# A change to a kernel

A Trainium2 kernel in Tile. Each change is traced through the code before it is run; then its result is given, and at the end why.

## The inputs

From the reference program:

~~~python
D_MODEL = 1024
BATCH = 1
SEQ = 2048
DEPTH = 1
HEAD_DIM = 64
HEADS_PER_GROUP = 8
DILATION_GROUPS = ((128, 1), (512, 4), (2048, 16))
N_GROUPS = len(DILATION_GROUPS)
ATTN_QKV_WIDTH = N_GROUPS * HEADS_PER_GROUP * HEAD_DIM
ATTN_OUT_WIDTH = HEADS_PER_GROUP * HEAD_DIM
BAND_BLOCK = 128
ROPE_THETA = 10000.0
LRU_WIDTH = 1024
LRU_BLOCKS = 16
LRU_BLOCK_WIDTH = LRU_WIDTH // LRU_BLOCKS
CONV_WIDTH = 4
LRU_C = 8.0
N_BRANCHES = 2
SPLIT_SIZES = (ATTN_QKV_WIDTH, ATTN_QKV_WIDTH, ATTN_QKV_WIDTH, ATTN_OUT_WIDTH,
               LRU_WIDTH, LRU_WIDTH, N_BRANCHES * D_MODEL)
IN_WIDTH = sum(SPLIT_SIZES)
SPLIT_POINTS = [int(v) for v in np.cumsum(SPLIT_SIZES)[:-1]]
DEEPNORM_ALPHA = (2.0 * DEPTH) ** 0.25
DEEPNORM_BETA = (8.0 * DEPTH) ** -0.25
LN_EPS = 1e-5
NEG_INF = -1e30
kernel_name = "hybrid_dilated_attn_rglru_deepnorm"
~~~

The reference program's inputs, by name, type and shape:

~~~text
x: float32 [1, 2048, 1024]
w_in: float32 [1, 1024, 9216]
b_in: float32 [1, 9216]
conv_w: float32 [1, 4, 1024]
conv_b: float32 [1, 1024]
lru_wr: float32 [1, 16, 64, 64]
lru_br: float32 [1, 1024]
lru_wi: float32 [1, 16, 64, 64]
lru_bi: float32 [1, 1024]
lru_lambda: float32 [1, 1024]
w_attn_proj: float32 [1, 512, 1024]
w_lru_proj: float32 [1, 1024, 1024]
w_out: float32 [1, 1024, 1024]
b_out: float32 [1, 1024]
ln_gain: float32 [1, 1024]
ln_bias: float32 [1, 1024]
~~~

## The kernel

This version passes the check below. Parts that the changes do not touch are left out, as marked.

~~~python
from contextlib import ExitStack
import concourse.bass as bass
import concourse.tile as tile
from concourse import mybir
from concourse.masks import make_identity
from concourse._compat import with_exitstack
F32 = mybir.dt.float32
F32R = mybir.dt.float32r
AF = mybir.ActivationFunctionType
ALU = mybir.AluOpType
PSUM = bass.MemoryType.PSUM
DRAM = bass.MemoryType.DRAM
P = 128
S = 2048
D = 1024
KT = 8
NCH = 4
CH = 512
HP = 4
NEG = 1e30
ALPHA = 2.0 ** 0.25
EPS = 1e-5
FT_Q, FT_K, FT_V = 0, 12, 24
FT_GA, FT_U, FT_GL, FT_MA, FT_MB = 36, 40, 48, 56, 64
@with_exitstack
def hybrid_block_kernel(ctx: ExitStack, tc: tile.TileContext, a: dict, out: bass.AP):
    nc = tc.nc
    sp, act, dve, pool, pe = nc.sync, nc.scalar, nc.vector, nc.gpsimd, nc.tensor
    def flat(t):
# ... lines 30 to 41 stand in the diff
    wo_scr = [dram.tile([P, D], F32, name=f"wo_scr{k}") for k in range(8)]
    u_scr = [dram.tile([P, CH], F32, name=f"u_scr{i}") for i in range(8)]
    cst = ctx.enter_context(tc.tile_pool(name="cst", bufs=1))
    ident = cst.tile([P, P], F32, name="ident")
    make_identity(nc, ident)
    mask = cst.tile([P, 256], F32, name="mask")
    pool.memset(mask, 0.0)
    pool.affine_select(out=mask[:, 0:P], in_=mask[:, 0:P], pattern=[[1, P]],
                       compare_op=ALU.is_ge, fill=NEG, base=0, channel_multiplier=-1)
    pool.affine_select(out=mask[:, P:256], in_=mask[:, P:256], pattern=[[-1, P]],
                       compare_op=ALU.is_ge, fill=NEG, base=0, channel_multiplier=1)
    b72 = cst.tile([P, 72], F32, name="b72")
    act.dma_start(b72, a["b_in"])
    bh = cst.tile([P, 72], F32, name="bh")
# ... lines 56 to 60 left out
    X = ctx.enter_context(tc.tile_pool(name="X", bufs=1))
    def big(slot, shape, dt, name):
        return (Y if slot[0] == "Y" else Z if slot[0] == "Z" else X).tile(shape, dt, name=name, tag=slot)
    now = {"n": 0}
    late, pe_late = [], []
    def later(lag, fn):
        late.append((now["n"] + lag, fn))
    def pe_later(lag, fn):
        pe_late.append((now["n"] + lag, fn))
    def run(queue):
        due = [x for x in queue if x[0] <= now["n"]]
        queue[:] = [x for x in queue if x[0] > now["n"]]
        for _, fn in due:
            fn()
    E = mybir.EngineType
    ctx.enter_context(tc.manual_schedule(engines={E.PE, E.Activation, E.DVE, E.Pool, E.SP}))
    UNIT = {1: "A11", 2: "A12", 3: "S4", 4: "A22", 5: "S1", 6: "S2", 7: "S3"}
    BLK = {1: "B11", 2: "B21", 3: "B22", 4: "T4", 5: "T1", 6: "T2", 7: "T3"}
# ... lines 79 to 81 left out
    stA = ctx.enter_context(ExitStack())
    sl_p = stA.enter_context(tc.tile_pool(name="sl_p", bufs=1))
    ps = stA.enter_context(tc.tile_pool(name="ps", bufs=2, space=PSUM))
# ... lines 85 to 88 left out
    def take(name, dt=F32R):
        if not vacant:
            raise RuntimeError(f"no slot at {now['n']}: {[x[1].name if hasattr(x[1],'name') else x[1] for x in home.values()]} chains {len(chains)}")
        i = vacant.pop(0)
        t = sl_p.tile([P, CH], dt, tag=f"s{i}", name=name)
        home[id(t)] = (i, t)
        return t
    def give(*ts):
        for t in ts:
            vacant.append(home.pop(id(t))[0])
    def give_sent(*ts):
        for t in ts:
            later(2, lambda t=t: give(t))
    lo_vacant = list(range(NL))
    def take_lo(name):
        i = lo_vacant.pop(0)
        return i, sl_p.tile([P, 2, CH], F32R, tag=f"lo{i}", name=name)
# ... lines 106 to 112 left out
    class Ask:
        def __init__(self, lag=1, need=0, keep=3, cond=None, **eng):
            self.lag, self.need, self.cond, self.eng = lag, need and need + keep, cond, eng
    def spend(**eng):
        for k, v in eng.items():
# ... lines 118 to 121 left out
    def run_chains():
        for ch in list(chains):
            while True:
                t, ask, gen, rank = ch
                if now["n"] < t + ask.lag or len(vacant) < ask.need:
# ... lines 127 to 137 left out
    XB = {}
    xr = {}
    def new_block(n):
        XB[n] = big(XSLOT[n], [P, 4, 2, CH], F32R, f"x{n}") if XSLOT[n] != "XA" else \
            sl_p.tile([P, 4, 2, CH], F32R, tag="XA", name=f"x{n}")
    def hi_lo(n, kk, src, eng=dve):
        t = XB[n][:, kk]
        act.activation(t[:, 0], src, AF.Copy)
        eng.tensor_tensor(out=t[:, 1], in0=src, in1=flat(t[:, 0]), op=ALU.subtract)
# ... lines 147 to 153 left out
        eng.tensor_tensor(out=out, in0=in0, in1=in1, op=op)
# ... lines 155 to 165 left out
    def sums(s):
        def add(n, x, y):
            t = raw[s, n] = take(f"{n}_{s}", F32)
            tt(pool if plan[s][0] and n == "S4" else dve, t, raw[s, x], raw[s, y], ALU.add)
        if plan[s][0]:
            add("S1", "A21", "A22")
            spend(DVE=.9)
        add("S2", "S1", "A11")
        add("S4", "S2", "A12")
# ... lines 175 to 178 left out
    def sum3(s):
        t = raw[s, "S3"] = raw.pop((s, "A21"))
        tt(dve, t, t, raw[s, "A11"], ALU.add)
        spend(DVE=.9)
    def prep_w(s, j):
        n = units_of(s)[j]
        r = raw.pop((s, n))
        h = take(f"h{n}_{s}")
        act.activation(h, r, AF.Copy)
        spend(ACT=.66)
        if (s, j // 2) not in LO:
            LO[s, j // 2] = take_lo(f"l{j}_{s}")
        l = LO[s, j // 2][1][:, j % 2]
        if plan[s][2] is None or not plan[s][0]:
            eng = pool if j % 2 == 0 and s not in (0, 1, len(seq)) else dve
            tt(eng, l, r, flat(h), ALU.subtract)
            if eng is pool:
# ... lines 196 to 200 left out
        if plan[s][2] and not plan[s][0] and (j % 2 or j == 6):
            jj = j - j % 2
            t = LO[s, j // 2][1][:, 0:j - jj + 1]
            later(2, lambda: sp.dma_start(wl_scr[plan[s][3]][:, jj:j + 1], flat(t)))
    def load_lo(s, j):
        t = LO[s, j // 2] = take_lo(f"l{j}_{s}")
        n = 1 if j == 6 else 2
        sp.dma_start(flat(t[1][:, 0:n]), wl_scr[plan[s][3]][:, j:j + n])
    def units_of(s):
        return ("A11", "A12", "A21", "A22") if plan[s][2] is None else [UNIT[p] for p in plan[s][2]]
# ... lines 211 to 213 left out
    def qk_chain(rw, f, c):
# ... lines 215 to 217 left out
        nm = f"{f}_{c}"
        yield Ask(need=1)
        sw = take("sw" + nm)
        for b in range(4):
            sp.dma_start(flat(sw)[32 * b:32 * b + 32], flat(rw)[32 * (b ^ 1):32 * (b ^ 1) + 32])
        yield Ask(lag=2, DVE=1.2 if c < 2 else 1.0, POOL=1.7)
        cos, sin = CS[c % 2]
        tt(dve, flat(rw), flat(rw), cos, ALU.mult)
        tt(pool, flat(sw), flat(sw), sin, ALU.mult)
        yield Ask(lag=1, need=1 if g else 0, DVE=1.2 if g else 1.0)
        if g == 0:
            rp = rw
            tt(dve, flat(rp), flat(rw), flat(sw), ALU.add)
            give(sw)
        else:
            rp = take("rp" + nm)
            v, r = "p (j r) -> p j r", 4 if g == 1 else 16
            tt(dve, blocks(flat(rp), g), flat(rw).rearrange(v, r=r), flat(sw).rearrange(v, r=r), ALU.add)
            give(rw, sw)
        if not isq:
            yield Ask()
            sp.dma_start(qk_scr["k", u][:, c * CH:(c + 1) * CH], flat(rp))
            give_sent(rp)
            return
        yield Ask(need=1, ACT=.66, DVE=.9)
        hi = take("hi" + nm)
        act.activation(hi, flat(rp), AF.Copy, scale=0.125)
        dve.scalar_tensor_tensor(out=rp, in0=flat(rp), scalar=0.125, in1=flat(hi), op0=ALU.mult, op1=ALU.subtract)
        yield Ask()
        for t, part in ((hi, "qh"), (rp, "ql")):
            dst = qk_scr[part, u]
            if g == 2:
                sp.dma_start(dst.rearrange("p (r i) -> p r i", r=16)[:, :, 32 * c:32 * c + 32],
                             flat(t).rearrange("p (r i) -> p r i", r=16))
# ... lines 252 to 261 stand in the diff
        st = {}
        def turn():
            tp = st["tp"] = ps.tile([P, 4, P], F32, tag="t", name=f"vtp{f}_{c}", bufs=2)
            for b in range(4):
                pe.transpose(tp[:, b, :], flat(vt)[:, b * P:(b + 1) * P], ident)
            give(vt)
        yield Ask(cond=lambda: tog["n"] < 2)
        tog["n"] += 1
# ... lines 270 to 279 stand in the diff
        yield Ask()
        sp.dma_start(dst, t)
        give_sent(t)
    def mg_chain(y, sgn, f, c, bank=None):
        i = f - FT_MA
        if bank is None:
            yield Ask(lag=0, ACT=.66)
        act.activation(y, y if bank is None else bank, AF.Tanh, scale=0.5 * sgn, bias=bh[:, f:f + 1])
        if now["n"] >= base[NQ - 1]:
            act.dma_start(mg_scr[i * P:(i + 1) * P, c * CH:(c + 1) * CH], y)
            give(y)
            return
        if base[len(seq) - 2] + 3 <= now["n"] < base[len(seq) + 2]:
            act.dma_start(mg_scr[i * P:(i + 1) * P, c * CH:(c + 1) * CH], y)
# ... lines 294 to 299 left out
    def silu_chain(y, sgn, f, c):
        yield Ask(lag=0, ACT=1.32, need=1)
        t = take(f"si{f}_{c}", F32)
        act.activation(t, y, AF.Tanh, scale=0.5 * sgn, bias=bh[:, f:f + 1])
        act.activation(y, y, AF.Identity, scale=0.5 * sgn, bias=bh[:, f:f + 1])
        yield Ask(DVE=.75)
        dve.scalar_tensor_tensor(out=y, in0=t, scalar=1.0, in1=y, op0=ALU.add, op1=ALU.mult)
        give(t)
        cs = slice(c * CH, (c + 1) * CH)
        if f < FT_U:
            i = f - FT_GA
            yield Ask()
            sp.dma_start(ga_scr[i * P:(i + 1) * P, cs], y)
            give_sent(y)
        else:
# ... lines 315 to 319 left out
            sp.dma_start(hb_scr[i * P:(i + 1) * P, cs], y)
            give_sent(y)
    lrn = cst.tile([P, 4, 8], F32, name="lrn")
    ubs = sl_p.tile([P, 8, 5, 5], F32, name="ubs")
    hst = sl_p.tile([P, 8, 2], F32, name="hst")
    ub_free = [sl_p.tile([P, CH + 4], F32, name=f"ub{j}") for j in range(3)]
    GLG, GW = {}, {}
    begun, gated, done = ({i: 0 for i in range(8)} for _ in range(3))
    gate = {"busy": False, "live": 0}
    put_off = (0, 2, 4, 6)
    def lru(i, c, ub):
        nm = f"{i}_{c}"
        f = FT_U + i
        if c == 1 and i in put_off:
            yield Ask(lag=0, need=1, keep=1, cond=lambda: len(ub_free) > 1)
            ub = ub_free.pop(0)
            sp.dma_start(ub[:, 3:3 + CH], u_scr[i])
        bring_gw = c in ((0, 1) if i in put_off else (0, 2))
        if bring_gw:
            yield Ask(lag=0, need=1, keep=1)
            gr = take("gr" + nm, F32)
            sp.dma_start(gr[:, 0:P], a["wr"][i])
            sp.dma_start(gr[:, P:2 * P], a["wi"][i])
        if c == 1 and i in put_off:
            yield Ask(lag=4)
        yield Ask(lag=0, need=1, keep=6, cond=lambda: gate["live"] < 2 and begun[i] == c, ACT=1.3, DVE=2.7)
        gate["live"] += 1
        begun[i] += 1
        v = take("v" + nm, F32)
        act.activation(ub[:, 0:3], ubs[:, i, c, 0:3], AF.Copy)
        act.activation(v, ub[:, 0:CH], AF.Identity, scale=lrn[:, 0, i:i + 1], bias=lr[:, 4, i:i + 1])
        for j in range(1, 4):
            dve.scalar_tensor_tensor(out=v, in0=ub[:, j:j + CH], scalar=lrn[:, j, i:i + 1], in1=v,
                                     op0=ALU.mult, op1=ALU.add)
        act.activation(ubs[:, i, c + 1, 0:3], ub[:, CH:CH + 3], AF.Copy)
        ub_free.append(ub)
        if bring_gw:
            yield Ask(ACT=.4, DVE=.4, lag=2, need=1, keep=1)
            w = GW[i] = take("gw" + nm)
            act.activation(w[:, 0:2 * P], gr[:, 0:2 * P], AF.Copy)
            tt(dve, w[:, 2 * P:], gr[:, 0:2 * P], flat(w[:, 0:2 * P]), ALU.subtract)
            give(gr)
        yield Ask(lag=0, cond=lambda: gated[i] == c)
# ... lines 363 to 367 left out
        yield Ask(lag=2, cond=lambda: not gate["busy"])
# ... lines 369 to 382 left out
        yield Ask(lag=2, need=3, keep=1, ACT=3.3, DVE=.75)
# ... lines 384 to 387 left out
        act.activation(e, tr, AF.Exp, scale=sp2n[:, i:i + 1], bias=sp2n[:, i:i + 1])
        act.activation(e, e, AF.Identity, scale=0.5, bias=half_t)
        act.activation(tr, tr, AF.Tanh, scale=sp2[:, i:i + 1], bias=sp2[:, i:i + 1])
# ... lines 391 to 400 left out
        act.activation(tr, tr, AF.Identity, bias=one_t)
# ... lines 402 to 434 left out
        for p, (kind, f0, f1) in enumerate(seq):
            plan.append((h, ((f0, kind), (f1, kind)), None if p == 0 else EDGE if p == len(seq) - 1 else FIRST if p == 1 else MID, p, kind))
    NQ = len(plan)
    ticks = [8 if pl[2] is None else 7 for pl in plan]
    base = [sum(ticks[:s]) for s in range(NQ + 1)]
# ... lines 440 to 445 left out
    def result(s, fi, c, bank, u):
        kind = plan[s][4]
        f = plan[s][1][fi][0]
        sgn = -1.0 if fi else 1.0
        nm = f"{f}_{c}"
# ... lines 451 to 478 left out
    def product(s, j):
        order = plan[s][2]
        if order is None:
            fi, k, c = PLAIN[j]
            n, x, first, last, end = f"A{fi + 1}{k + 1}", XB[f"B{k + 1}{c + 1}"], k == 0, k == 1, c == 1
        else:
            n, x, first, last, end = UNIT[order[j]], XB[BLK[order[j]]], True, True, True
# ... lines 486 to 503 left out
    def evacuate(s, j):
        half, _, order, _, _ = plan[s]
        b = Q["b"]
        c0, c1 = 2 * half, 2 * half + 1
# ... lines 508 to 569 left out
    for s, pl in enumerate(plan):
        if pl[0] and pl[4] == "ug":
# ... lines 572 to 574 left out
            at(base[s] - 12, lambda i=i: start_chain(lru(i, 1, None)))
# ... lines 576 to 582 left out
    def comb(kk):
        r11, r12, r22 = (xr["c" + b, kk] for b in ("B11", "B12", "B22"))
        tt(dve, r11, r11, r12, ALU.subtract)
        tt(dve, r12, r22, r12, ALU.subtract)
        tt(dve, r22, r11, r22, ALU.add)
        spend(DVE=2.1)
    def comb4(kk):
        tt(dve, xr["cB21", kk], xr["cB22", kk], xr["cB21", kk], ALU.subtract)
# ... lines 591 to 601 left out
    def bring(t, b, c):
        at(t - 3, lambda: [keep_raw(b, c, kk) for kk in K4])
        at(t, lambda: [one_block(b, kk) for kk in K4])
    E0 = base[len(seq)] - 7
    for t, b, c in ((2, "B11", 2), (3, "B21", 2), (6, "B12", 3), (7, "B22", 3)):
        bring(E0 + t, b, c)
# ... lines 608 to 613 left out
    for f in range(8):
        at(base[len(seq) + 16 + f], lambda f=f: sp.dma_start(wf_scr[f], a["w_f1"][f]))
        at(base[len(seq) + 24 + f], lambda f=f: sp.dma_start(wo_scr[f], a["w_out"][f * P:(f + 1) * P]))
# ... lines 617 to 626 left out
    at(base[len(seq)] - 10, drop_cs)
    at(base[len(seq)] + 12, lambda: load_cs(1))
    HALF = (slice(0, 64), slice(64, P))
    USLOT = (("X3", "X2"), ("X0", "X4"), ("Y0", "X1"))
    VSLOT = {(0, 0): "X5", (2, 0): "Y1", (1, 0): "Y2", (0, 1): "X5", (2, 1): "Y1", (1, 1): "Y2"}
    units = {}
    def unit(u):
        return (0, 2, 1)[u % 3], u // 3
    def unit_parts(u):
        qs, ks = USLOT[u % 3]
        g, hp = unit(u)
        q = {n: qk_scr[n, 4 * g + hp] for n in ("qh", "ql", "k")}
        units[u] = [None, None]
        def k_part(j):
            cols = slice(j * S // 2, (j + 1) * S // 2)
            def split(t):
                K = units[u][1]
                if u == 0:
                    act.activation(K[:, 0, t], flat(K[:, 1, t]), AF.Copy)
                    eng = dve
                else:
                    pool.tensor_copy(K[:, 0, t], flat(K[:, 1, t]))
                    eng = pool
                eng.tensor_tensor(out=K[:, 1, t], in0=flat(K[:, 1, t]), in1=flat(K[:, 0, t]), op=ALU.subtract)
            def fn():
                if j == 0:
                    units[u][1] = big(ks, [P, 2, S], F32R, f"B{u}")
# ... lines 654 to 660 stand in the diff
                if i == 0:
                    units[u][0] = big(qs, [P, 2, S], F32R, f"A{u}")
                sp.dma_start(flat(units[u][0][:, i]), q[n])
            return fn
        return [k_part(0), k_part(1), q_part(0, "qh"), q_part(1, "ql")]
    VT = {}
    def v_parts(g, j):
        src = v_scr[g][j]
# ... lines 669 to 675 stand in the diff
                elif g == 1:
                    sp.dma_start(V[:, 4 * i:4 * i + 4], src[i * CH:(i + 1) * CH].rearrange("(j r) f -> j r f", r=4))
                else:
                    sp.dma_start(V[:, 4 * i:4 * i + 4], src.rearrange("(i r) f -> i r f", r=16)[:, 4 * i:4 * i + 4])
            return fn
        return [part(i) for i in range(4)]
    def scales():
        lam = lr[:, 7, :]
        yield Ask(lag=1, DVE=.4)
        t = [cst.tile([P, 8], F32, name=f"spt{i}") for i in range(4)]
        dve.tensor_scalar(out=t[0], in0=lam, scalar1=-1.0, scalar2=None, op0=ALU.mult)
        dve.tensor_tensor(out=t[1], in0=lam, in1=t[0], op=ALU.min)
        act.activation(t[1], t[1], AF.Exp)
        yield Ask(lag=1, DVE=.4)
        dve.tensor_scalar(out=t[2], in0=t[1], scalar1=2.0, scalar2=None, op0=ALU.add)
        yield Ask(lag=1, DVE=.8)
        dve.reciprocal(out=t[2], in_=t[2])
        dve.tensor_tensor(out=t[1], in0=t[1], in1=t[2], op=ALU.mult)
        dve.tensor_tensor(out=t[2], in0=t[1], in1=t[1], op=ALU.mult)
        dve.tensor_scalar(out=t[3], in0=t[2], scalar1=1.0 / 17, scalar2=1.0 / 15, op0=ALU.mult, op1=ALU.add)
        for c in (13, 11, 9, 7, 5, 3, 1):
            yield Ask(lag=1, DVE=.4)
            dve.tensor_tensor(out=t[3], in0=t[3], in1=t[2], op=ALU.mult)
            dve.tensor_scalar(out=t[3], in0=t[3], scalar1=1.0 / c, scalar2=None, op0=ALU.add)
        dve.tensor_tensor(out=t[3], in0=t[3], in1=t[1], op=ALU.mult)
        dve.tensor_scalar(out=t[0], in0=t[0], scalar1=0.0, scalar2=2.0, op0=ALU.max, op1=ALU.mult)
        dve.scalar_tensor_tensor(out=sp2, in0=t[3], scalar=4.0, in1=t[0], op0=ALU.mult, op1=ALU.add)
# ... lines 703 to 748 left out
    first, second, third, firstv = unit_parts(0), unit_parts(1), unit_parts(2), v_parts(0, 0)
    low = NS
    where = [(s, j) for s in range(NQ) for j in range(ticks[s])]
    for T, (s, j) in enumerate(where):
# ... lines 753 to 758 left out
        for fn in events.pop(T, []):
# ... lines 760 to 762 left out
        if s == NQ - 1:
            for fn in ((), first[:2], first[2:], second[:2], firstv, second[2:], ())[j]:
# ... lines 765 to 777 left out
        n += 1
        assert n < len(where) + 60, (len(chains), late, pe_late)
    now["n"] = n
    assert not events, events
    stA.close()
    stB = ctx.enter_context(ExitStack())
    at_p = stB.enter_context(tc.tile_pool(name="at_p", bufs=2, reuse_waits="tile"))
    Y = stB.enter_context(tc.tile_pool(name="Y", bufs=1, reuse_waits="tile"))
    aps = stB.enter_context(tc.tile_pool(name="aps", bufs=2, space=PSUM, reuse_waits="tile"))
    def prev(g, n):
        if g == 0:
            return n - 1 if n >= 1 else None
        if g == 1:
# ... lines 791 to 870 stand in the diff
        if scale is None:
            act.activation(h, r, AF.Copy)
            eng.tensor_tensor(out=l, in0=r, in1=flat(h), op=ALU.subtract)
        else:
            act.activation(h, r, AF.Copy, scale=scale)
            dve.scalar_tensor_tensor(out=l, in0=r, scalar=scale, in1=flat(h), op0=ALU.mult, op1=ALU.subtract)
    def prep_wl(f, lag):
        if f % 2 == 0:
            WL["t"] = big(("X2", "X5", "X0", "X1")[f // 2], [P, 2, 2, 8, P], F32R, f"wl{f}")
        t = WL[f] = WL["t"][:, f % 2]
        for j in range(2):
            ks = slice(4 * j, 4 * j + 4)
            sp.dma_start(flat(t[:, 1, ks]), wf_scr[f][:, 4 + 4 * j:8 + 4 * j])
            later(lag, lambda ks=ks: split(t[:, 0, ks], t[:, 1, ks], 0.5))
    def load_h(c, k, lag):
        if k % 4 == 0:
# ... lines 887 to 919 stand in the diff
    for f in range(4, 8):
        prep_wl(f, f - 3)
    stB.close()
    Z = ctx.enter_context(tc.tile_pool(name="Z", bufs=1, reuse_waits="tile"))
# ... lines 924 to 979 stand in the diff
        t = WA[f] = WA["t"][:, f % 4]
        sp.dma_start(flat(t[:, 1]), wf_scr[f][:, 0:4])
        later(lag, lambda: split(t[:, 0], t[:, 1], 0.5))
    def load_wo(k):
        if k % 2 == 0:
            WO["t"] = big(("Z2", "X5", "X0", "X1")[k // 2], [P, 2, 2, D], F32R, f"wo{k}")
        WO[k] = WO["t"][:, k % 2]
        for j in range(2):
            cs = slice(j * CH, (j + 1) * CH)
            sp.dma_start(flat(WO[k][:, 1, cs]), wo_scr[k][:, cs])
    def split_wo(k, j):
        cs = slice(j * CH, (j + 1) * CH)
        split(WO[k][:, 0, cs], WO[k][:, 1, cs])
    def load_at(c, k, lag):
        if k == 0:
            AT[c] = big("X2", [P, 4, 2, CH], F32R, f"at{c}")
# ... lines 996 to 1002 stand in the diff
        c, f = divmod(n, 8)
        GB[n] = gt(f"gB{n}")
        sp.dma_start(GB[n], mg_scr[D + f * P:D + (f + 1) * P, c * CH:(c + 1) * CH])
    def yb_job(n):
        c, f = divmod(n, 8)
        cs = slice(c * CH, (c + 1) * CH)
        run(late)
        if n + 2 < 32:
            load_gb(n + 2)
        yb = fp.tile([P, CH], F32, tag="y", name=f"yb{c}{f}", bufs=4)
        for k in range(8):
            xx = HH[c, k]
            pe.matmul(yb, WL[f][:, 0, k], xx[:, 0], start=(k == 0), stop=False)
# ... lines 1016 to 1019 left out
        gb = GB.pop(n)
        dve.scalar_tensor_tensor(out=gb, in0=gb, scalar=1.0, in1=yb, op0=ALU.add, op1=ALU.mult)
        later(1, lambda: sp.dma_start(yb_scr[f * P:(f + 1) * P, cs], gb))
        now["n"] += 1
    YG = {}
    def load_ya(i):
        c, f = divmod(i, 8)
        cs = slice(c * CH, (c + 1) * CH)
        YG[i] = gt(f"gA{i}"), rc_p.tile([P, CH], F32, tag="rc", name=f"ybr{i}")
        sp.dma_start(YG[i][0], mg_scr[f * P:(f + 1) * P, cs])
        sp.dma_start(YG[i][1], yb_scr[f * P:(f + 1) * P, cs])
    load_gb(0)
    load_gb(1)
    for n in range(32):
        c, f = divmod(n, 8)
        if c + 1 < NCH:
            for k in range(2 * f, 2 * f + 2) if f < 4 else ():
                load_h(c + 1, k, min(k + 2, 7) - f)
        elif f < 4:
            for k in range(2 * f, 2 * f + 2):
                prep_wa(k, k + 2 - f if k < 6 else 4)
        if n in (12, 14, 28, 29, 30, 31):
            load_wo({12: 0, 14: 1, 28: 2, 29: 3, 30: 4, 31: 5}[n])
        if n == 26:
            for k in range(4):
                load_at(0, k, k + 2)
        for k in range(1 if 16 <= n < 20 else 2 if n >= 30 else 0):
            later(0, lambda q=wo.pop(0): split_wo(*q))
        yb_job(n)
        if n >= 30:
# ... lines 1050 to 1055 stand in the diff
    for _ in range(5):
        run(late)
        run(pe_late)
        now["n"] += 1
    run(late)
    stC.close()
    vx_p = ctx.enter_context(tc.tile_pool(name="vx_p", bufs=1, reuse_waits="tile"))
    vec = []
    def load_vec(j):
        vec.append(vx_p.tile([P, D], F32, name=f"vec{j}"))
        sp.dma_start(vec[j], a["vecs"][j:j + 1, :].broadcast_to([P, D]))
    epst = cst.tile([P, 1], F32, name="epst")
    dve.memset(epst, EPS)
    ME, XR, MS = {}, {}, {}
    def ya_job(i):
        c, f = divmod(i, 8)
        if i + 3 < 32:
            load_ya(i + 3)
        ga, yb = YG.pop(i)
        ya = fp.tile([P, CH], F32, tag="y", name=f"ya{c}{f}", bufs=4)
# ... lines 1076 to 1080 left out
        if f == 0:
            ME[c] = big(("Z0", "Z1")[c % 2], [P, 8, CH], F32, f"me{c}")
        dve.scalar_tensor_tensor(out=ga, in0=ga, scalar=1.0, in1=ya, op0=ALU.add, op1=ALU.mult)
        pool.tensor_tensor(out=ME[c][:, f], in0=ga, in1=yb, op=ALU.add)
    def load_xr(tt):
        XR[tt] = vx_p.tile([P, D], F32, tag="x", name=f"x{tt}", bufs=3)
        sp.dma_start(XR[tt], a["x"][tt * P:(tt + 1) * P, :])
    def split_m(tt, ks=slice(0, 8)):
        c, b = divmod(tt, 4)
        m = ME[c][:, ks, b * P:(b + 1) * P]
        if ks.start == 0:
            MS[tt] = tuple(vx_p.tile([P, 8, P], F32R, tag=t, name=f"{t}{tt}", bufs=2) for t in ("mh", "ml"))
        mh, ml = (t[:, ks] for t in MS[tt])
        act.activation(mh, m, AF.Copy)
        dve.tensor_tensor(out=ml, in0=m, in1=flat(mh), op=ALU.subtract)
    def out_job(tt):
        rows = slice(tt * P, (tt + 1) * P)
        x = XR.pop(tt)
        dve.scalar_tensor_tensor(out=x, in0=x, scalar=ALPHA, in1=vec[0], op0=ALU.mult, op1=ALU.add)
        mh, ml = MS.pop(tt)
        last = tt == 15
        parts = [slice(0, CH), slice(CH, CH + 256), slice(CH + 256, D)] if last else [slice(0, CH), slice(CH, D)]
        zz = [fp.tile([P, CH], F32, tag="z", name=f"z{tt}{n}", bufs=3)[:, 0:hs.stop - hs.start] for n, hs in enumerate(parts)]
        for k0, k1 in ((0, 6), (6, 8)) if tt == 0 else ((0, 8),) if tt % 4 else ((0, 7), (7, 8)):
            for z, hs in zip(zz, parts):
                for k in range(k0, k1):
                    w = WO[k]
                    pe.matmul(z, mh[:, k], w[:, 0, hs], start=(k == 0), stop=False)
                    pe.matmul(z, mh[:, k], w[:, 1, hs], start=False, stop=False)
                    pe.matmul(z, ml[:, k], w[:, 0, hs], start=False, stop=(k == 7))
        if tt + 1 < 16:
            load_xr(tt + 1)
            split_m(tt + 1, slice(0, 8 if (tt + 1) % 4 else 7))
        st_ = cst.tile([P, 4, 6], F32, tag="st", name=f"st{tt}", bufs=2)
        n = 0
        for z, hs in zip(zz, parts):
            dve.tensor_tensor(out=x[:, hs], in0=x[:, hs], in1=z, op=ALU.add)
            step = 256 if last else CH
            for q in range(hs.start, hs.stop, step):
                dve.bn_stats(out=st_[:, n, :], in_=x[:, q:q + step])
                n += 1
        mv = cst.tile([P, 4], F32, tag="mv", name=f"mv{tt}", bufs=2)
        dve.bn_aggr(out=mv[:, 0:2], in_=st_[:, 0:n])
        act.activation(mv[:, 2:3], mv[:, 1:2], AF.Sqrt, bias=epst)
        halves = (slice(0, CH), slice(CH, D))
        def centre(hs):
            dve.scalar_tensor_tensor(out=x[:, hs], in0=x[:, hs], scalar=mv[:, 0:1], in1=vec[1][:, hs],
                                     op0=ALU.subtract, op1=ALU.mult)
        centre(halves[0])
        dve.reciprocal(out=mv[:, 2:3], in_=mv[:, 2:3])
        dve.tensor_scalar(out=mv[:, 1:2], in0=mv[:, 1:2], scalar1=EPS, scalar2=-0.5, op0=ALU.add, op1=ALU.mult)
        dve.tensor_tensor(out=mv[:, 3:4], in0=mv[:, 2:3], in1=mv[:, 2:3], op=ALU.mult)
        dve.tensor_scalar(out=mv[:, 3:4], in0=mv[:, 3:4], scalar1=mv[:, 1:2], scalar2=1.5, op0=ALU.mult, op1=ALU.add)
        dve.tensor_tensor(out=mv[:, 2:3], in0=mv[:, 2:3], in1=mv[:, 3:4], op=ALU.mult)
        for hs, eng in zip(halves, (sp, act) if last else (act, act)):
            if hs.start:
                centre(hs)
            dve.scalar_tensor_tensor(out=x[:, hs], in0=x[:, hs], scalar=mv[:, 2:3], in1=vec[2][:, hs],
                                     op0=ALU.mult, op1=ALU.add)
# ... lines 1140 to 1204 left out
def kernel(**inputs):
# ... lines 1206 to 1211 left out
    arrays, aps = {}, {}
    for name, v in lay.items():
        arrays[f"in_{name}_dram"] = v
        aps[name] = nc.dram_tensor(f"in_{name}_dram", v.shape, _mybir.dt.from_np(v.dtype), kind="ExternalInput").ap()
# ... lines 1216 to 1220 left out
~~~

## The check

Each version is built for the chip and then run in the instruction-level simulator with its race detector on. The run must end, and the outputs must be finite and agree with the reference within bounds. A version can fail by a data race, a semaphore race, a deadlock, NaN or inf, wrong values, a read of memory that it has not written, or a refusal by the build. The simulator fills memory that was never written with NaN and refuses most reads of bytes that still belong to an earlier tile. Tile gives a tile its slot at its first write; tiles of one tag take their slots in the order in which the code first writes them, while other ready work may be reordered; a deadlock over slots is found when the kernel is built.

## Change 1, to the kernel above

~~~diff
--- before.py
+++ after.py
@@ -30,12 +30,13 @@
         return t.bitcast(F32)
     dram = ctx.enter_context(tc.tile_pool(name="dram", bufs=1, space=DRAM))
     ga_scr = dram.tile([4 * P, S], F32, name="ga_scr")
-    o_scr = [[dram.tile([S, 132], F32, name=f"o_scr{g}{hp}") for hp in range(HP)] for g in range(3)]
+    o_scr = [[dram.tile([P, S], F32, name=f"o_scr{g}{hp}") for hp in range(HP)] for g in range(3)]
+    st_scr = dram.tile([S, 48], F32, name="st_scr")
     at_scr = dram.tile([4 * P, S], F32, name="at_scr")
     hb_scr = dram.tile([D, S], F32, name="hb_scr")
     mg_scr = dram.tile([2 * D, S], F32, name="mg_scr")
     yb_scr = dram.tile([D, S], F32, name="yb_scr")
-    v_scr = [[dram.tile([S, 260], F32, name=f"v_scr{g}{j}") for j in range(2)] for g in range(3)]
+    v_scr = [[dram.tile([S, 256], F32, name=f"v_scr{g}{j}") for j in range(2)] for g in range(3)]
     qk_scr = {(n, u): dram.tile([P, S], F32, name=f"{n}_scr{u}") for u in range(12) for n in ("qh", "ql", "k")}
     wl_scr = [dram.tile([P, 7, CH], F32, name=f"wl_scr{p}") for p in range(36)]
     wf_scr = [dram.tile([P, 12, P], F32, name=f"wf_scr{f}") for f in range(8)]
@@ -252,10 +253,7 @@
             else:
                 sp.dma_start(dst[:, c * CH:(c + 1) * CH], flat(t))
         give_sent(hi, rp)
-    vs_free = [sl_p.tile([P, 4, 130], F32, name=f"vs{j}") for j in range(2)]
-    for t in vs_free:
-        dve.memset(t[:, :, 0:1], 1.0)
-        dve.memset(t[:, :, 129:130], 1.0)
+    vs_free = [sl_p.tile([P, 4, P], F32, name=f"vs{j}") for j in range(2)]
     tog = {"n": 0}
     def v_chain(vt, sgn, f, c):
         g, hp = divmod(f - FT_V, 4)
@@ -270,10 +268,10 @@
         pe_later(2, turn)
         yield Ask(lag=3, cond=lambda: len(vs_free) > 0, ACT=.66)
         vs = vs_free.pop(0)
-        act.activation(vs[:, :, 1:129], st["tp"], AF.Copy, scale=sgn)
+        act.activation(vs, st["tp"], AF.Copy, scale=sgn)
         tog["n"] -= 1
         yield Ask()
-        dst = v_scr[g][hp // 2][c * CH:(c + 1) * CH, (hp % 2) * 130:(hp % 2) * 130 + 130]
+        dst = v_scr[g][hp // 2][c * CH:(c + 1) * CH, (hp % 2) * P:(hp % 2) * P + P]
         sp.dma_start(dst.rearrange("(b p) f -> p b f", p=P), vs)
         vs_free.append(vs)
     def store_chain(t, dst):
@@ -654,7 +652,7 @@
                 sp.dma_start(flat(units[u][1][:, 1, cols]), q["k"][:, cols])
                 for i in range(2):
                     c0 = (2 * j + i) * CH
-                    later(3 + i, lambda c0=c0: split(slice(c0, c0 + CH)))
+                    later(3 + i if u < 2 else 1, lambda c0=c0: split(slice(c0, c0 + CH)))
             return fn
         def q_part(i, n):
             def fn():
@@ -669,7 +667,7 @@
         def part(i):
             def fn():
                 if i == 0:
-                    VT[g, j] = big(VSLOT[g, j], [P, 16, 260], F32, f"V{g}{j}")
+                    VT[g, j] = big(VSLOT[g, j], [P, 16, 256], F32, f"V{g}{j}")
                 V = VT[g, j]
                 if g == 0:
                     sp.dma_start(V[:, 4 * i:4 * i + 4], src[i * CH:(i + 1) * CH].rearrange("(n p) f -> p n f", p=P))
@@ -791,80 +789,103 @@
             return n - 4 if n >= 4 else None
         return None
     st = {}
-    def step_s(m):
-        u, n = divmod(m, 16)
+    sta, ot = {}, {}
+    def first(i, j):
+        u, q = divmod(i, 4)
+        g, _ = unit(u)
+        return 0 if prev(g, 4 * q + j) is not None else P
+    def scores(i):
+        u, q = divmod(i, 4)
         g, _ = unit(u)
         A, B = units[u]
-        pv = prev(g, n)
-        lo = 0 if pv is not None else P
-        s = [aps.tile([P, CH], F32, tag="s", name=f"s{m}{h}", bufs=4) for h in range(2)]
-        if n % 4 == 0:
-            st["osb"] = at_p.tile([P, 4, 132], F32, tag="osb", name=f"osb{m}", bufs=6)
-        osb = st["osb"]
-        for i, (x, y) in enumerate(((0, 0), (1, 0), (0, 1))):
-            for h, hs in enumerate(HALF):
-                q, K = A[hs, x, n * P:(n + 1) * P], B[hs, y]
-                if g == 2:
-                    k = K.rearrange("p (c r i) -> p r c i", c=4, r=16)[:, max(n - 1, 0):n + 1]
-                elif pv is None:
-                    k = K[:, n * P:(n + 1) * P]
-                elif g == 0:
-                    k = K[:, (n - 1) * P:(n + 1) * P]
-                else:
-                    c, r = divmod(n, 4)
-                    k = K[:, (c - 1) * CH:(c + 1) * CH].rearrange("p (c r j) -> p r c j", c=2, r=4)[:, r]
-                pe.matmul(s[h][:, (0 if g == 2 and n else lo):256], q, k, start=(i == 0), stop=(i == 2))
-        p = at_p.tile([P, 2, 256], F32, tag="p", name=f"p{m}", bufs=5)
+        if q == 0:
+            sta[u] = at_p.tile([P, 16, 4], F32, tag="sta", name=f"sta{u}", bufs=3)
+            ot[u] = at_p.tile([P, S], F32, tag="ot", name=f"ot{u}")
+        for w in range(2):
+            s = st["s", i, w] = [aps.tile([P, 2, 256], F32, tag="s", name=f"s{i}{w}{h}", bufs=4) for h in range(2)]
+            for j in range(2):
+                n = 4 * q + 2 * w + j
+                lo = first(i, 2 * w + j)
+                for x, y in ((0, 0), (1, 0), (0, 1)):
+                    for h, hs in enumerate(HALF):
+                        K = B[hs, y]
+                        if g == 2:
+                            k = K.rearrange("p (i r) -> p r i", r=16)[:, n]
+                        elif lo:
+                            k = K[:, n * P:(n + 1) * P]
+                        elif g == 0:
+                            k = K[:, (n - 1) * P:(n + 1) * P]
+                        else:
+                            c, r = divmod(n, 4)
+                            k = K[:, (c - 1) * CH:(c + 1) * CH].rearrange("p (c r j) -> p r c j", c=2, r=4)[:, r]
+                        pe.matmul(s[h][:, j, lo:256], A[hs, x, n * P:(n + 1) * P], k, start=(x + y == 0), stop=(y == 1))
+    def peak(i, j, h):
+        u, q = divmod(i, 4)
+        lo = first(i, j)
+        if h == 0:
+            st["p", i, j] = at_p.tile([P, 2, 256], F32, tag="p", name=f"p{i}{j}", bufs=8)
+        dve.tensor_tensor_reduce(out=st["p", i, j][:, h, lo:256], in0=st["s", i, j // 2][h][:, j % 2, lo:256],
+                                 in1=mask[:, lo:256], scale=1.0, scalar=3e38, op0=ALU.add, op1=ALU.min,
+                                 accum_out=sta[u][:, 4 * q + j, h:h + 1])
+    def expo(i, j, h):
+        u, q = divmod(i, 4)
+        p = st["p", i, j][:, h, first(i, j):256]
+        s = sta[u][:, 4 * q + j]
+        act.activation(p, p, AF.Exp, scale=-1.0, bias=s[:, h:h + 1], accum_out=s[:, 2 + h:3 + h])
+    def turn(i, j):
+        p = st.pop(("p", i, j))
+        pt = st["t", i, j] = aps.tile([P, 4, P], F32, tag="t", name=f"pt{i}{j}", bufs=3)
         for h in range(2):
-            mm = osb[:, n % 4, 130 + h:131 + h]
-            dve.tensor_tensor_reduce(out=p[:, h, lo:256], in0=s[h][:, lo:256], in1=mask[:, lo:256],
-                                     scale=1.0, scalar=3e38, op0=ALU.add, op1=ALU.min, accum_out=mm)
-            act.activation(p[:, h, lo:256], p[:, h, lo:256], AF.Exp, scale=-1.0, bias=mm)
-        st["p", m] = (p, lo, osb)
-    def step_t(m):
-        p, lo, osb = st["p", m]
-        pt = aps.tile([P, 4, P], F32, tag="t", name=f"pt{m}", bufs=2)
-        ptb = at_p.tile([P, 4, P], F32, tag="pt", name=f"ptb{m}", bufs=3)
-        for h in range(2):
-            for x in range(lo // P, 2):
+            for x in range(first(i, j) // P, 2):
                 pe.transpose(pt[:, 2 * h + x, :], p[:, h, x * P:(x + 1) * P], ident)
-        dst, src = ptb, pt
-        if lo:
-            dst, src = (t.rearrange("p (h x) f -> p h x f", x=2)[:, :, 1, :] for t in (ptb, pt))
-        if m % 3 == 1 or m % 3 and not 176 <= m < 187:
+    def bring(i, j, eng):
+        dst, src = at_p.tile([P, 4, P], F32, tag="pt", name=f"ptb{i}{j}", bufs=5), st["t", i, j]
+        st["t", i, j] = dst
+        if first(i, j):
+            dst, src = (t.rearrange("p (h x) f -> p h x f", x=2)[:, :, 1, :] for t in (dst, src))
+        if eng is act:
             act.activation(dst, src, AF.Copy)
         else:
             dve.tensor_copy(dst, src)
-        st["t", m] = ptb
-    def step_v(m):
-        u, n = divmod(m, 16)
+    def values(i):
+        u, q = divmod(i, 4)
         g, hp = unit(u)
         V = VT[g, hp // 2]
-        vo = 130 * (hp % 2)
-        p, lo, osb = st.pop(("p", m))
-        ptb = st.pop(("t", m))
-        if n % 2 == 0:
-            st["o"] = aps.tile([P, 2, 130], F32, tag="o", name=f"o{m}", bufs=2)
-        o = st["o"]
-        pv = prev(g, n)
-        for h in range(2):
-            for x in range(lo // P, 2):
-                kb = n if x else pv
-                pe.matmul(o[:, n % 2, h * 65:h * 65 + 65], ptb[:, 2 * h + x, :], V[:, kb, vo + h * 65:vo + h * 65 + 65],
-                          start=(x == lo // P), stop=(x == 1))
-        if n % 2:
-            b = n % 4 - 1
-            dve.tensor_copy(osb[:, b:b + 2, 0:130], o)
-        if n % 4 == 3:
-            dst = o_scr[g][hp]
+        o = st["o", i] = aps.tile([P, 4, P], F32, tag="o", name=f"o{i}", bufs=1)
+        for j in range(4):
+            ptb = st.pop(("t", i, j))
+            n = 4 * q + j
+            for x in range(first(i, j) // P, 2):
+                for h, hs in enumerate(HALF):
+                    v0 = P * (hp % 2) + 64 * h
+                    pe.matmul(o[hs, j, :], V[:, n if x else prev(g, n), v0:v0 + 64], ptb[:, 2 * h + x, :],
+                              start=(x == first(i, j) // P), stop=(x == 1))
+    def leave(i):
+        u, q = divmod(i, 4)
+        g, hp = unit(u)
+        o, t = st.pop(("o", i)), ot[u]
+        cs = slice(q * CH, (q + 1) * CH)
+        if g == 0:
+            dve.tensor_copy(t[:, cs].rearrange("p (b q) -> p b q", b=4), o)
+        elif g == 1:
+            dve.tensor_copy(t[:, cs].rearrange("p (j r) -> p j r", r=4), o.rearrange("p r j -> p j r"))
+        else:
+            dve.tensor_copy(t.rearrange("p (j r) -> p j r", r=16)[:, :, 4 * q:4 * q + 4], o.rearrange("p r j -> p j r"))
+        if g < 2:
+            later(1, lambda: sp.dma_start(o_scr[g][hp][:, cs], t[:, cs]))
+        elif q == 3:
+            later(1, lambda: sp.dma_start(o_scr[g][hp], t))
+        if q == 3:
+            f0 = 4 * (3 * hp + g)
+            dst = st_scr[:, f0:f0 + 4]
             if g == 0:
-                dst = dst[(n - 3) * P:(n + 1) * P].rearrange("(b q) f -> q b f", b=4)
-            elif g == 1:
-                c = n // 4
-                dst = dst[c * CH:(c + 1) * CH].rearrange("(q r) f -> q r f", r=4)
+                later(1, lambda: sp.dma_start(dst.rearrange("(n q) f -> q n f", q=P), sta[u]))
+            elif g == 2:
+                later(1, lambda: sp.dma_start(dst.rearrange("(q n) f -> q n f", q=P), sta[u]))
             else:
-                dst = dst.rearrange("(q r) f -> q r f", r=16)[:, n - 3:n + 1]
-            later(2, lambda: act.dma_start(dst, osb))
+                for c in range(4):
+                    later(1, lambda c=c: sp.dma_start(dst[c * CH:(c + 1) * CH].rearrange("(q r) f -> q r f", r=4),
+                                                      sta[u][:, 4 * c:4 * c + 4]))
     WL, WA, WO, HH, AT = {}, {}, {}, {}, {}
     def split(h, l, scale=None, eng=dve):
         r = flat(l)
@@ -887,33 +908,73 @@
             HH["t"] = big((("X3", "X4"), ("Z0", "Z1"))[c % 2][k // 4], [P, 4, 2, CH], F32R, f"h{c}{k}")
         t = HH[c, k] = HH["t"][:, k % 4]
         sp.dma_start(flat(t[:, 1]), hb_scr[k * P:(k + 1) * P, c * CH:(c + 1) * CH])
-        later(lag, lambda: split(t[:, 0], t[:, 1], eng=dve if c else pool))
-    NB = 12 * 16
+        def parts():
+            if c:
+                split(t[:, 0], t[:, 1])
+            else:
+                pool.tensor_copy(t[:, 0], flat(t[:, 1]))
+                pool.tensor_tensor(out=t[:, 1], in0=flat(t[:, 1]), in1=flat(t[:, 0]), op=ALU.subtract)
+        later(lag, parts)
+    NG = 48
     for fn in v_parts(2, 0) + third:
         fn()
-    VORD = {0: (1, 0), 4: (0, 1), 5: (2, 1), 6: (1, 1)}
+    VORD = {1: (1, 0), 16: (0, 1), 20: (2, 1), 24: (1, 1)}
     loads = []
-    for m in range(NB + 4):
-        u, n = divmod(m, 16)
+    for i in range(NG + 2):
+        u = i // 4
+        on, off = i < NG, 0 < i <= NG
         run(late)
-        if m < NB:
-            step_s(m)
-        if 3 <= m < NB + 3:
-            step_t(m - 3)
-        if m >= 4:
-            step_v(m - 4)
-        if n == 1 and 1 <= u <= 9:
+        if i in VORD:
+            loads += v_parts(*VORD[i])
+        if i % 4 == 0 and 1 <= u <= 9:
             loads += unit_parts(u + 2)
-        if n == 7 and u in VORD:
-            loads += v_parts(*VORD[u])
-        if loads:
-            loads.pop(0)()
-        if u == 11 and n in (1, 2):
-            prep_wl(n - 1, 4)
-        if u == 11 and 3 <= n < 11:
-            load_h(0, n - 3, 4)
-        if u == 11 and n in (11, 12):
-            prep_wl(n - 9, 9)
+        for _ in range(2):
+            if loads:
+                loads.pop(0)()
+        if on:
+            scores(i)
+        if i > 1:
+            leave(i - 2)
+        if off:
+            expo(i - 1, 3, 0)
+            expo(i - 1, 3, 1)
+        if on:
+            peak(i, 0, 0)
+            peak(i, 0, 1)
+            expo(i, 0, 0)
+            peak(i, 1, 0)
+        if off:
+            turn(i - 1, 0)
+            bring(i - 1, 0, act)
+            turn(i - 1, 1)
+            bring(i - 1, 1, dve)
+        if on:
+            expo(i, 0, 1)
+            peak(i, 1, 1)
+            peak(i, 2, 0)
+        if off:
+            turn(i - 1, 2)
+            bring(i - 1, 2, act)
+        if on:
+            expo(i, 1, 0)
+        if off:
+            turn(i - 1, 3)
+            bring(i - 1, 3, act if i % 2 and u % 3 != 1 else dve)
+            values(i - 1)
+        if on:
+            peak(i, 2, 1)
+            peak(i, 3, 0)
+            peak(i, 3, 1)
+            expo(i, 1, 1)
+            expo(i, 2, 0)
+            expo(i, 2, 1)
+        if i in (41, 42):
+            prep_wl(i - 41, 4)
+        if 44 <= i < 48:
+            load_h(0, 2 * (i - 44), 1)
+            load_h(0, 2 * (i - 44) + 1, 1)
+        if i in (46, 47):
+            prep_wl(i - 44, 4)
         now["n"] += 1
     now["n"] += 9
     run(late)
@@ -924,56 +985,67 @@
     rc_p = ctx.enter_context(tc.tile_pool(name="rc_p", bufs=4, reuse_waits="tile"))
     fp = ctx.enter_context(tc.tile_pool(name="fp", bufs=2, space=PSUM, reuse_waits="tile"))
     stC = ctx.enter_context(ExitStack())
-    cb_p = stC.enter_context(tc.tile_pool(name="cb_p", bufs=3, reuse_waits="tile"))
+    cb_p = stC.enter_context(tc.tile_pool(name="cb_p", bufs=2, reuse_waits="tile"))
+    wt_p = stC.enter_context(tc.tile_pool(name="wt_p", bufs=1, reuse_waits="tile"))
     def gt(name):
         return rc_p.tile([P, CH], F32, tag="gt", name=name)
+    W = {}
+    def load_stats():
+        W["s"] = wt_p.tile([P, 16, 48], F32, name="stats")
+        sp.dma_start(W["s"], st_scr.rearrange("(b p) f -> p b f", p=P))
+        sel = W["sel"] = wt_p.tile([P, 12, 2, 64], F32R, name="sel")
+        pool.memset(flat(sel), 1.0)
+        for sgn in (1, -1):
+            pool.affine_select(out=sel, in_=flat(sel), pattern=[[-4 * sgn, 12], [-2 * sgn, 2], [0, 64]],
+                               compare_op=ALU.is_ge, fill=0.0, base=0 if sgn > 0 else 1, channel_multiplier=sgn)
+    def weigh():
+        v = W["s"].rearrange("p b (k g f) -> p (b k) g f", g=3, f=4)
+        w = wt_p.tile([P, 64, 3, 2], F32, name="wgt")
+        M = wt_p.tile([P, 64, 2], F32, name="wmx")
+        hl = W["hl"] = wt_p.tile([P, 928], F32R, name="whl")
+        m = [v[:, :, g, 0:2] for g in range(3)]
+        dve.memset(flat(hl[:, 768:]), 0.0)
+        dve.tensor_tensor(out=M, in0=m[0], in1=m[1], op=ALU.min)
+        dve.tensor_tensor(out=M, in0=M, in1=m[2], op=ALU.min)
+        for g in range(3):
+            dve.tensor_tensor(out=w[:, :, g], in0=M, in1=m[g], op=ALU.subtract)
+        act.activation(w, w, AF.Exp)
+        def norm():
+            for g in range(3):
+                dve.tensor_tensor(out=v[:, :, g, 0:2], in0=w[:, :, g], in1=v[:, :, g, 2:4], op=ALU.mult)
+            dve.tensor_tensor(out=M, in0=m[0], in1=m[1], op=ALU.add)
+            dve.tensor_tensor(out=M, in0=M, in1=m[2], op=ALU.add)
+            dve.reciprocal(out=M, in_=M)
+            for g in range(3):
+                dve.tensor_tensor(out=w[:, :, g], in0=w[:, :, g], in1=M, op=ALU.mult)
+            p = hl[:, 0:768].rearrange("p (k g h e) -> p k g h e", g=3, h=2, e=2)
+            act.activation(p[..., 0], w, AF.Copy)
+            dve.tensor_tensor(out=p[..., 1], in0=w, in1=flat(p[..., 0]), op=ALU.subtract)
+        later(1, norm)
+    def spread(c):
+        tp = fp.tile([P, 4, P], F32, tag="ct", name=f"wtp{c}", bufs=1)
+        for b in range(4):
+            k = 48 * (4 * c + b)
+            pe.transpose(tp[:, b, :], flat(W["hl"][:, k:k + P]), ident)
+        wt = W[c] = wt_p.tile([P, CH], F32R, tag="wT", name=f"wT{c}", bufs=2)
+        act.activation(wt.rearrange("p (b q) -> p b q", b=4), tp, AF.Copy)
     def combine(c, hp):
         cs = slice(c * CH, (c + 1) * CH)
         nm = f"{c}{hp}"
-        oc = cb_p.tile([P, 3, 4, 132], F32, tag="oc", name="oc" + nm)
+        oc = cb_p.tile([P, 4, CH], F32, tag="oc", name="oc" + nm)
         for g in range(3):
-            sp.dma_start(oc[:, g], o_scr[g][hp][cs].rearrange("(j r) f -> j r f", r=4))
-        mm = oc[:, :, :, 130:132]
-        ov = [oc[:, g, :, 1:129] for g in range(3)]
-        M = cb_p.tile([P, 4, 2], F32, tag="cM", name="cM" + nm)
-        E_ = cb_p.tile([P, 3, 4, 2], F32, tag="cE", name="cE" + nm)
-        L = cb_p.tile([P, 3, 4, 2], F32, tag="cL", name="cL" + nm)
-        cg = {}
-        def weights():
-            dve.tensor_tensor(out=M, in0=mm[:, 0], in1=mm[:, 1], op=ALU.min)
-            dve.tensor_tensor(out=M, in0=M, in1=mm[:, 2], op=ALU.min)
+            sp.dma_start(oc[:, g], o_scr[g][hp][:, cs])
+        sp.dma_start(oc[:, 3], ga_scr[hp * P:(hp + 1) * P, cs])
+        def mix():
             for g in range(3):
-                dve.tensor_tensor(out=E_[:, g], in0=M, in1=mm[:, g], op=ALU.subtract)
-            act.activation(E_, E_, AF.Exp)
-        def norm():
-            ga = cb_p.tile([P, CH], F32, tag="ga", name="ga" + nm)
-            sp.dma_start(ga, ga_scr[hp * P:(hp + 1) * P, cs])
-            cg["ga"] = ga
-            for g in range(3):
-                dve.tensor_tensor(out=L[:, g, :, 0:1], in0=E_[:, g, :, 0:1], in1=oc[:, g, :, 0:1], op=ALU.mult)
-                dve.tensor_tensor(out=L[:, g, :, 1:2], in0=E_[:, g, :, 1:2], in1=oc[:, g, :, 129:130], op=ALU.mult)
-            dve.tensor_tensor(out=M, in0=L[:, 0], in1=L[:, 1], op=ALU.add)
-            dve.tensor_tensor(out=M, in0=M, in1=L[:, 2], op=ALU.add)
-            dve.reciprocal(out=M, in_=M)
-            for g in range(3):
-                dve.tensor_tensor(out=E_[:, g], in0=E_[:, g], in1=M, op=ALU.mult)
-                o = ov[g].rearrange("p r (e d) -> p r e d", e=2)
-                pool.tensor_tensor(out=o, in0=o, in1=E_[:, g].unsqueeze(3).broadcast_to([P, 4, 2, 64]), op=ALU.mult)
-            pool.tensor_tensor(out=ov[0], in0=ov[0], in1=ov[1], op=ALU.add)
-            pool.tensor_tensor(out=ov[0], in0=ov[0], in1=ov[2], op=ALU.add)
-        def turn():
-            tp = fp.tile([P, 4, P], F32, tag="ct", name="ctp" + nm, bufs=1)
-            for r in range(4):
-                pe.transpose(tp[:, r, :], oc[:, 0, r, 1:129], ident)
-            def gate():
-                ga = cg["ga"]
-                gv = ga.rearrange("p (j r) -> p r j", r=4)
-                dve.tensor_tensor(out=gv, in0=gv, in1=tp, op=ALU.mult)
-                later(1, lambda: sp.dma_start(at_scr[hp * P:(hp + 1) * P, cs], ga))
-            gate()
-        later(1, weights)
-        later(2, norm)
-        pe_later(4, turn)
+                bc = fp.tile([P, CH], F32, tag="z", name=f"bc{nm}{g}", bufs=3)
+                pe.matmul(bc, W["sel"][:, 3 * hp + g].rearrange("p h d -> p (h d)"), W[c], start=True, stop=True)
+                dve.tensor_tensor(out=oc[:, g], in0=oc[:, g], in1=bc, op=ALU.mult)
+            for g in (1, 2):
+                pool.tensor_tensor(out=oc[:, 0], in0=oc[:, 0], in1=oc[:, g], op=ALU.add)
+            pool.tensor_tensor(out=oc[:, 3], in0=oc[:, 0], in1=oc[:, 3], op=ALU.mult)
+            later(1, lambda: sp.dma_start(at_scr[hp * P:(hp + 1) * P, cs], oc[:, 3]))
+        pe_later(2, mix)
     def prep_wa(f, lag):
         if f % 4 == 0:
             WA["t"] = big(("X3", "X4")[f // 4], [P, 4, 2, 4, P], F32R, f"wa{f}")
@@ -996,7 +1068,7 @@
         t = AT[c]
         sp.dma_start(flat(t[:, k, 1]), at_scr[k * P:(k + 1) * P, c * CH:(c + 1) * CH])
         later(lag, lambda: split(t[:, k, 0], t[:, k, 1]))
-    cmb = {3 + (3 * i) // 2: divmod(i, 4) for i in range(16)}
+    cmb = {4 + (3 * i) // 2: divmod(i, 4) for i in range(16)}
     wo = [(k, j) for k in range(4) for j in range(2)] + [(4, 0), (5, 0), (4, 1), (5, 1), (6, 0), (7, 0), (6, 1), (7, 1)]
     GB = {}
     def load_gb(n):
@@ -1050,6 +1122,12 @@
             load_ya(n - 30)
         if n in cmb:
             combine(*cmb[n])
+            if cmb[n][1] == 0:
+                pe_later(1, lambda c=cmb[n][0]: spread(c))
+        if n == 0:
+            load_stats()
+        if n == 1:
+            weigh()
     load_wo(6)
     load_wo(7)
     load_ya(2)
~~~

### Trace

1. The hunks, in order.
- DRAM: `o_scr` becomes [P, S], `v_scr` becomes [S, 256], and `st_scr` [S, 48] is new.
- `vs_free` becomes [P, 4, P]; the two memsets of ones go.
- `v_chain` copies into the whole of `vs` and stores at column `(hp % 2) * P`.
- `k_part`: the lag of `split` drops to 1 for u ≥ 2.
- `VT` tiles become [P, 16, 256].
- `step_s/t/v` become `scores`, `peak`, `expo`, `turn`, `bring`, `values`, `leave`. PSUM tags are "s" (4), "t" (3), "o" (1); SBUF tags "sta", "ot", "p", "pt". The key view for g == 2 changes.
- `load_h` splits chunk 0 on Pool.
- The attention loop runs 50 trips for 48 groups of four blocks, with a new `VORD`.
- `cb_p` has 2 buffers; `wt_p`, `load_stats`, `weigh`, `spread` are new; `combine` uses a selection matmul.
- `cmb` starts at n = 4; `spread`, `load_stats`, `weigh` are called in the `yb_job` loop.

2. PSUM. "s" is 2 × 256 fp32 = 2 KiB, as are "t" and "o": 4 + 3 + 1 = 8 banks, which fits. Do the two j groups in one "s" bank disturb each other? Group j = 0 issues all three matmuls before j = 1 sets `start`; the Trainium skill, "PSUM — Partial Sum Buffer", states that this clears bits and leaves data. The two heads are different row tiles and have separate tiles `s[h]`. In `values`, `o[hs, j, :]` for h = 0 and 1 lies in partitions 0–63 and 64–127, different quadrants, so the interleaved groups stay independent. All four j are written before `leave` copies `o`.

3. Slot order. At trip i, `scores(i)` needs the four "s" slots, last read by `peak(i-1, ...)` in the previous trip. `values(i-1)` needs "o", read by `leave(i-2)` earlier in the same trip. `turn(i-1, 3)` reuses the "t" slot of j = 0, freed by `bring(i-1, 0, act)` just before. "p": four tiles of i-1 plus four of i make 8. "ot" with 2 buffers: `ot[u+2]` is first written at trip 4u+10, and the last store of `ot[u]` runs at trip 4u+6. No cycle appears.

4. Load timing. At i = 4u, `unit_parts(u + 2)` reuses the slots of unit u-1, whose last `scores` ran at trip 4u-1. K halves load at 4u with splits at 4u+1, Q at 4u+1; use begins at 4u+8. V (0,1) goes into "X5" at i = 16: the queue is V0..V3, k0, k1, q0, q1, two per trip. V (0,0) is last read by `values(15)`, which runs in trip 16, after the pops in program order. The load waits on SP for that release. `values(15)` needs only `turn`, `bring` and `leave(14)`, none behind that SP DMA, so the wait ends. The same holds for (2,1) at 20 and (1,1) at 24. `load_h(0, …)` at i = 44 takes "X3" from unit 9, done at trip 39. `prep_wl(2)` at 46 takes "X5" after `values(39)`.

5. Unit 2's K split. `third` runs before the loop with lag 3 + i if u < 2 else 1; u = 2 gives 1, so it runs at trip 1, before `scores(8)`. Whether the splits of units 0 and 1 are flushed lies in lines left out.

6. The g == 2 key layout. Who writes `qk_scr["k", u]`? `qk_chain`, unchanged: `tt(dve, blocks(flat(rp), g), flat(rw).rearrange(v, r=r), ...)` with r = 16, then `sp.dma_start(qk_scr["k", u][:, c * CH:(c + 1) * CH], flat(rp))`. The body of `blocks` is left out. The layout of `rp` is still fixed by printed lines: the Q store reads the same `rp` as `"p (r i) -> p r i", r=16`, and the old reader used `"p (c r i) -> p r c i", c=4, r=16`. So K column 512c + 32r + i holds token 512c + 16i + r.

7. The new reader is `K.rearrange("p (i r) -> p r i", r=16)[:, n]`, columns 16m + n for m = 0..127. Does it pick the tokens of residue n? Take n = 0: m = 0 gives column 0, token 0, right. m = 1 gives column 16 (r = 0, i = 16), token 256, where token 16 is wanted. m = 2 gives column 32 (r = 1, i = 0), token 1, where 32 is wanted. For n = 15, m = 127: column 2047, token 2047, right by coincidence; m = 0 gives column 15, token 240 in place of 15. The diff has no hunk in lines 211–251 that alters the K store. V is loaded by `"(i r) f -> i r f", r=16`, so `V[:, n]` row m is token 16m + n. Scores thus pair with the wrong values, in units 1, 4, 7, 10. All those columns are written and finite, so the effect is wrong attention, not NaN. Shape is legal: `prev` returns None for g == 2, lo = 128, 128 columns on both sides.

8. Statistics. `peak` writes `sta[..., 0:2]`, `expo` accumulates into `[..., 2:4]`; the last `expo` of a group precedes `leave` by a trip. `f0 = 4 * (3 * hp + g)` covers columns 0..47 over 12 units. Token maps: g = 0 gives n·128 + q, g = 1 gives 512c + 4q + r, g = 2 gives 16q + n, matching the copies into `ot`. Whether the accumulator starts from zero per instruction the Trainium skill does not say.

9. `weigh`. `v` index (b k) runs over 16 blocks × 4 head pairs = 64. `hl` column is 48b + 12hp + 4g + 2h + e, 768 in all. `norm` overwrites `v[..., 0:2]` after `w` is formed and `m` then aliases the products, as intended. `spread` reads columns k..k+127, at most 720 + 127 = 847 < 928, the tail memset to zero. `sel` keeps partition p where p − 4a − 2h ≥ 0 and 1 − p + 4a + 2h ≥ 0, that is p = 4a + 2h or the next, with a = 3hp + g: high and low parts are summed. `norm` runs at trip 3 at the latest and `spread(0)` is queued at trip 4 ahead of the time `mix` falls due (lag 1 against 2).

10. Operands. `dve.tensor_tensor(out=oc[:, g], in0=oc[:, g], in1=bc)` has one PSUM input; Pool touches only SBUF. `pool.affine_select` writing F32R and the view `p[..., 0]` of the rank-5 `p` are new forms on which the printed lines settle nothing. SBUF grows by "ot" 16 KiB, "p" 6 KiB, "pt" 4 KiB, less about 12 KiB of "osb"; the total cannot be formed.

11. Weighing. Slots, banks and the combine path close. A refusal by the build from step 10 would come first but is not shown. The key view of step 7 mismatches the stored layout on every schedule and corrupts one of three groups in every head, with finite values. The forecast is wrong values.

Verdict before the run: it gives wrong values (chance of passing: 7 in 100).

### Result

The version deadlocked.

~~~text
DeadlockException: Deadlock detected!
Tile oc02_19189 (needed by I-19190, InstDMACopy from kernel.py::1037) is waiting for a slot of tag 'oc' of pool 'cb_p' (bufs=2); all of that tag's slots are held by oc00_19063, oc01_19099.
Tile bc030_19348 (needed by I-19349, InstMatmult from kernel.py::1042) is waiting for a slot of tag 'z' of pool 'fp' (bufs=3); all of that tag's slots are held by bc020_19297, bc021_19300, bc022_19303.
If the tiles on a line above must be live at the same time, raise bufs= for their tag or give some of them another tag.
  line 1295, in kernel: with _tile.TileContext(nc) as tc:
~~~

## Trying a fix

The message has the load of `oc02` (I-19190) waiting for one of two `oc` slots, held by `oc00` and `oc01`; `bc030`, short of a `z` slot behind `bc020` to `bc022`, looks like its consequence. `cmb` calls `combine` at n = 4, 5, 7. `yb_job` has already raised `now`, so `oc00`'s `mix` falls due in job 7 (`pe_late` likely runs there) and its `later(1)` store in job 8. After job 7, `oc02`'s load enters the `sp` queue ahead of that store, which alone frees `oc00`. Cutting `cb_p` to `bufs=2` set this off. The store must precede the load: issue it inside `mix`. A third buffer costs 8 KiB of an unknown total. Step 7's key view is a separate fault that the deadlock hides; it gets the stored layout back.

~~~diff
--- before.py
+++ after.py
@@ -811,5 +811,5 @@
                         K = B[hs, y]
                         if g == 2:
-                            k = K.rearrange("p (i r) -> p r i", r=16)[:, n]
+                            k = K.rearrange("p (c r i) -> p r c i", c=4, r=16)[:, n]
                         elif lo:
                             k = K[:, n * P:(n + 1) * P]
@@ -1045,5 +1045,5 @@
                 pool.tensor_tensor(out=oc[:, 0], in0=oc[:, 0], in1=oc[:, g], op=ALU.add)
             pool.tensor_tensor(out=oc[:, 3], in0=oc[:, 0], in1=oc[:, 3], op=ALU.mult)
-            later(1, lambda: sp.dma_start(at_scr[hp * P:(hp + 1) * P, cs], oc[:, 3]))
+            sp.dma_start(at_scr[hp * P:(hp + 1) * P, cs], oc[:, 3])
         pe_later(2, mix)
     def prep_wa(f, lag):
~~~

Calls two apart in `cmb` are three jobs apart, and `mix` runs three jobs after its call, so each store now stands on `sp` before the load that reuses its slot. It waits only on work emitted earlier, which closes the cycle without more SBUF. The key view yields 4 × 32 columns of residue n, in query order. Left-out lines, the accumulated sums and the selection matmul's rounding remain unrun; a pass is likelier than not. Chance of passing: 77 in 100.

The patched version passed the check.

The run confirms that with the store written inside `mix` the build ends and the outputs agree; the patched version was not run on a chip. The patch breaks the cycle, where the try wrote "closes", and so cures the fault for the check. It gives up the one-job gap in which `sp` could take other work before waiting on Pool's product. "The store must precede the load" holds while both stand on `sp` and `oc` has two buffers. That `pe_late` runs in the job was a guess about left-out lines of `yb_job`. The pass bears it out: were `pe_late` run only after the loop, the store of `oc00` would still be written behind the load of `oc02`. The key-view hunk was not tested alone, but it allocates no tile and moves no instruction, so the end of the deadlock is owed to the other hunk.

## Why change 1 failed

In a queue kept in written order, as the deadlock and the pass show `sp` to be here (`tc.manual_schedule` names `E.SP`), a load that waits for a slot holds back everything written behind it, so the release cannot stand there. Before the change the last reader of `oc` was `pe.transpose` on PE, the store read `ga`, and `cb_p` had `bufs=3`. For the key view the rule is that a reader follows the layout its writer stored; the old view with `c=4, r=16` did.

On a chip. The build stops while the instructions are being ordered, so no program exists and nothing reaches a chip.

The trace in hindsight. Step 1 recorded "`cb_p` has 2 buffers", and no step followed tag "oc". Step 3's "No cycle appears" covered only the attention tags. Step 9 compared the lags of `spread` and `mix` but never placed the store that `mix` queues. Step 11's "Slots, banks and the combine path close" was therefore false for slots and for the combine path, where the cycle lies.

The printed code gave the counts: entries i and i+2 of `cmb` are 3 trips apart, while `oc` stays live until trip n+4 (1 for the counter, 2 for `mix`, 1 for the store).

Step 4's "K halves load at 4u" is off at trips 16, 20, 24, where four V parts go first and K follows two trips later; its "Q at 4u+1" is late by two trips there as well. The splits still come before use.

The numbers of step 7 recount correctly. Its effect on the outputs was not run, since the build stopped first, and the patched version restores the stored layout. The forecast of wrong values rested on it, and the deadlock came first.

To carry over. When a change lowers a tag's `bufs` or moves a tile's last reader onto the queue that first writes the next tile of that tag, in a manually scheduled kernel, list by trip the first write and last read of each tile. Where both stand on one queue, the read that frees a slot must be written before the write that needs it. Where they stand on different queues, nothing that the freeing read waits for may be held behind that write.
